# A change to a kernel

A Trainium2 kernel in raw Bass. Each change is traced through the code before it is run; then its result is given, and at the end why.

## The inputs

From the reference program:

~~~python
D_MODEL = 1024
BATCH = 1
SEQ = 256
DEPTH = 2
N_MIXERS = 2
N_META = 16
GDN_HEADS = 8
GDN_HEAD_DIM = 128
GDN_WIDTH = GDN_HEADS * GDN_HEAD_DIM
GDN_CONV = 4
CHUNK = 64
META_PAD = (-N_META) % CHUNK
SC_WIDTH = D_MODEL
SC_CONV = 3
D_FF = 2816
FFN_CONV = 3
N_LAYERS_A = (DEPTH + 1) // 2
N_LAYERS_B = DEPTH // 2
ALPHA = (2.0 * DEPTH) ** 0.25
BETA_INIT = (8.0 * DEPTH) ** -0.25
LN_EPS = 1e-5
RMS_EPS = 1e-6
L2_EPS = 1e-6
Q_BLOCK = 128
P_DIM = 256
MLA_HEADS = 8
MLA_NOPE = 64
MLA_ROPE = 32
MLA_V = 64
Q_LORA = 256
KV_LORA = 256
ROPE_BASE = 10000.0
SB_HEADS = 8
SB_DIM = 64
FOX_HEADS = 16
FOX_DIM = 64
D_FF_2 = ((-(-8 * D_MODEL // 3)) + 255) // 256 * 256
DEEPNORM_ALPHA = (2.0 * DEPTH) ** 0.25
DEEPNORM_BETA = (8.0 * DEPTH) ** -0.25
N_EVEN = (DEPTH + 1) // 2
N_ODD = DEPTH // 2
IN_A = Q_LORA + KV_LORA + MLA_ROPE
IN_B = 3 * SB_HEADS * SB_DIM
IN_C = 3 * FOX_HEADS * FOX_DIM + FOX_HEADS
MIX_A = MLA_HEADS * MLA_V + SB_HEADS * SB_DIM
def setup_inputs(seed=0):
    out = dict(first_inputs(seed))
    for name, value in second_inputs(seed + 1).items():
        if name != "x":
            out[name + "_2"] = value
    return out
def setup_inputs(seed=0):
    import zlib
    import numpy as np
    out = dict(_drawn_inputs(seed))
    spreads = {}
    factors = {'a_norm': 8.0, 'a_q_norm_2': 8.0, 'a_kv_norm_2': 8.0, 'ple_b_gate_2': 8.0}
    for name, (base, spread) in spreads.items():
        noise = np.random.default_rng([zlib.crc32(name.encode()), seed]).standard_normal(out[name].shape)
        drawn = base * np.exp(spread * noise) if base else spread * noise
        out[name] = __import__('jax').numpy.asarray(drawn.astype(out[name].dtype))
    for name, factor in factors.items():
        out[name] = (out[name] * factor).astype(out[name].dtype)
    return out
~~~

## The kernel

This version passes the check below. Parts that the changes do not touch are left out, as marked.

~~~python
from contextlib import ExitStack
import numpy as np
import concourse.bass as bass
from concourse import mybir
F32 = mybir.dt.float32
F32R = mybir.dt.float32r
ALU = mybir.AluOpType
ACT = mybir.ActivationFunctionType
AX = mybir.AxisListType.X
P = 128
D = 1024
KT = D // P
SEQ, META = 256, 16
L = SEQ + META
FF = 2816
FT = FF // P
HEADS_A = 8
CH = 128
PROB = 17
SUB = 16
ALPHA = 4.0 ** 0.25
RING = 4
# ... lines 23 to 28 left out
U = {}
NU = 0
for _n, _c in _SIZES:
    U[_n] = NU
# ... lines 33 to 57 left out
ROW_BASE = {}
# ... lines 59 to 69 left out
LAST_ORDER = [_last_order(n) for n in range(8)]
# ... lines 71 to 78 left out
def _bank_uses():
    names = ["gates", "decay1", "decay2", "decay3", "decay4", "mean", "ss_k", "rk"]
# ... lines 81 to 92 stand in the diff
SUB_BANKS = [(0, 1, 14), (2, 3, 10), (4, 5, 6), (7, 8, 9, 11, 12, 13)]
SUB_PLACE = {_j: (_b, PROB * sum(SUB - 1 - _i for _i in _js[:_n])) for _b, _js in enumerate(SUB_BANKS) for _n, _j in enumerate(_js)}
GROUPS = [slice(0, 6), slice(6, 12), slice(12, PROB)]
CHUNK = [slice(0, META), slice(META, META + CH), slice(META + CH, L)]
Q_PART = [slice(0, META + CH), slice(META + CH, L)]
PART = [slice(0, N_MIX - CH), slice(N_MIX - CH, N_MIX)]
def conv_unit(j):
    return U["kq"] + j if j < 12 else U["qv"] + j - 12
# ... lines 101 to 104 left out
def build(nc, w, h0, par, ca, cb, cs, pin, out):
    with ExitStack() as ctx:
        sems = {}
        def S(name):
            if name not in sems:
                sems[name] = ctx.enter_context(nc.semaphore(name))
            return sems[name]
        def sb(name, shape, dt=F32, where=ctx):
            return where.enter_context(nc.sbuf_tensor(name, shape, dt))
        raw = sb("raw", [P, RING, D])
        w_hi = sb("w_hi", [P, RING, D], F32R)
# ... lines 116 to 119 left out
        x_hi = sb("x_hi", [P, KT, L], F32R)
        x_lo = sb("x_lo", [P, KT, L], F32R)
# ... lines 122 to 125 left out
        negmean = sb("negmean", [P, RING])
# ... lines 127 to 134 left out
        bank = [ctx.enter_context(nc.psum_tensor(f"bank{i}", [P, 512], F32)) for i in range(8)]
        acc, misc = bank[:4], bank[4:]
# ... lines 137 to 148 left out
        with ExitStack() as gdn:
            con_g = sb("con_g", [P, NCA - 2 * P], where=gdn)
            kqv = sb("kqv", [P, 24, L], where=gdn)
            E = sb("E", [P, PROB, P], where=gdn)
            X = sb("X", [P, PROB, P], where=gdn)
# ... lines 154 to 158 left out
            packed = sb("packed", [P, 2, P], where=gdn)
# ... lines 160 to 170 left out
            col = sb("col", [P, 9, PROB], where=gdn)
            e_last = sb("e_last", [P, 8], where=gdn)
            masks = sb("masks", [P, 3, P], F32R, where=gdn)
            state1, state2 = E[:, 0:8, :], E[:, 8:16, :]
            v_new, v_new0, v_wide = T[:, 0:8, :], T[:, 16, :], T[:, 8:16, :]
            scratch = X[:, :, :].rearrange("p a n -> p (a n)")
            e_own, y_own = [scratch[:, 272 * i:272 * i + 272].rearrange("p (a n) -> p a n", n=SUB) for i in range(2)]
            BETA, NEG_G, TO_END, E_G, SS, K_SCALE, K_DEC, K_NORM, NEG_E = range(9)
        cv = sb("cv", [P, 2, N_MIX])
        sl = sb("sl", [P, 2, N_MIX])
        av = sb("av", [P, 2, N_MIX])
# ... lines 182 to 187 left out
        probT = sb("probT", [P, 2, 384])
# ... lines 189 to 217 left out
        with ExitStack() as fox:
# ... lines 219 to 221 left out
            dn = sb("dn", [P, SEQ], F32R, where=fox)
            yp_hi = sb("yp_hi", [P, KT, SEQ], F32R, where=fox)
            yp_lo = sb("yp_lo", [P, KT, SEQ], F32R, where=fox)
            v_f = sq[:, :, :].rearrange("p a n -> p (a n)")[:, 0:2048].rearrange("p (i g n) -> p i g n", i=2, g=2)
# ... lines 226 to 235 left out
        def v_banks(g):
            first = U["f_v"] + 2 * g
            return [acc[first % RING], acc[(first + 1) % RING]]
# ... lines 239 to 250 left out
        def was_read(eng, name):
            b, n = BANK_USE[name]
            eng.wait_ge(S(f"misc{b}_free"), n + 1)
# ... lines 254 to 257 left out
        def one_head(base, hd, sign=0):
# ... lines 259 to 297 left out
        def _(pe):
# ... lines 299 to 306 left out
            def panels(u0, n, N, x_set=None, x=(x_hi, x_lo)):
                def body(u, s, j, x_before=None):
                    slot = s % RING
                    start_unit(u, s)
                    for k in range(KT):
                        if x_before is not None:
                            pe.wait_ge(S("x_ready"), x_before + k + 1)
                        c = slice(k * P, k * P + P)
                        mm = three(acc[slot][:, 0:N], w_hi[:, slot, c], w_lo[:, slot, c], x[0][:, k, 0:N],
                                   x[1][:, k, 0:N], k == 0, k == KT - 1)
                    mm.then_inc(S("unit_done"), 1)
# ... lines 318 to 324 stand in the diff
                    for q, u in enumerate((u0, u0 + 1)):
                        if i == 0:
                            pe.wait_ge(S("lo_ready"), u + 1)
                            pe.wait_ge(S("acc_used"), released + q if released < u0 else u0)
                            pe.wait_ge(S("x_hi"), hi + 1)
                        elif q == 0:
                            pe.wait_ge(S("x_hi"), hi + i + 1)
                        o = acc[u % RING][:, 0:N]
                        mm = pe.matmul(o, w_hi[:, u % RING, c], x[0][:, k, 0:N], start=(i == 0), stop=False)
                        if i == q == 0 and owed[0]:
# ... lines 335 to 340 stand in the diff
                    for u in (u0, u0 + 1):
                        mm = pe.matmul(acc[u % RING][:, 0:N], w_hi[:, u % RING, c], x[1][:, k, 0:N], start=False, stop=(i == KT - 1))
                        if i == KT - 1:
                            mm.then_inc(S("unit_done"), 1)
            def pair_by_tile(u0, N, x_set, x):
                for k in range(KT):
                    pe.wait_ge(S("x_ready"), X_LO_BEFORE[x_set] + k + 1)
                    c = slice(k * P, k * P + P)
                    for u in (u0, u0 + 1):
# ... lines 350 to 352 left out
                        if k == KT - 1:
                            mm.then_inc(S("unit_done"), 1)
# ... lines 355 to 358 left out
            def variance(n, N):
                pe.wait_ge(S("sq_sum"), n + 1)
                pe.matmul(misc[0][:, 0:N], C("ones"), hs[:, 0:N], start=True, stop=True).then_inc(S("ln_var"), 1)
# ... lines 362 to 492 left out
            def decayed_q(b):
                o = take(f"qg{b}")
                for i in range(2):
                    mm = pe.matmul(o[:, 256 * i:256 * i + 256], one_head(64, 2 * b - 2 + i), two_parts(1, 64)[:, META:L], start=True, stop=True)
                mm.then_inc(filled(f"qg{b}"), 1)
# ... lines 498 to 576 left out
            pe.wait_ge(S("sub_in"), 16)
# ... lines 578 to 586 stand in the diff
                    first_product(lv, g)
# ... lines 588 to 590 left out
                if lv == 4:
                    pe.wait_ge(S("kqv_silu"), 12)
                    grams(1, 0, 8, "kq1")
                    grams(2, 0, 8, "kq2")
                elif lv == 5:
                    pe.wait_ge(S("kqv_silu"), 16)
# ... lines 597 to 601 left out
            pe.wait_ge(S("packed"), 2)
# ... lines 603 to 607 left out
            pe.matmul(o[:, 0:P], Y[:, 0, :], v_beta[:, 0, :], start=True, stop=True).then_inc(filled("vn0"), 1)
            decayed_q(2)
            turned("kt2", [kqv[:, hd, CHUNK[1]] for hd in heads_of(1)])
            for c in range(2):
                turned(f"vt{c + 1}", [kqv[:, 16 + hd, CHUNK[c + 1]] for hd in heads_of(0)])
            pe.wait_ge(S("v_spread"), 1)
            was_read(pe, "kt0")
            for i in range(2):
                o = take(f"s1.{i}")
# ... lines 617 to 632 stand in the diff
                was_read(pe, f"vn1.{i}")
                o = take(f"s2.{i}")
                for hd in heads_of(i):
                    mm = pe.matmul(o[:, quarter(hd)], k_dec[:, 1 + hd, :], v_new[:, hd, :], start=True, stop=True)
                mm.then_inc(filled(f"s2.{i}"), 1)
# ... lines 638 to 738 left out
            def softmax_heads(n, base, scores, v):
                def score(hd):
                    if base + hd >= 2:
                        pe.wait_ge(S("sm_max"), base + hd - 1)
                    scores(hd).then_inc(S("sm_scores"), 1)
                def turn(hd):
                    g = base + hd
                    pe.wait_ge(S("sm_probs"), g + 1)
                    if g >= 2:
                        pe.wait_ge(S("sm_turned_copied"), g - 1)
                    o = misc[2 + hd % 2]
                    for j in range(3):
                        mm = pe.transpose(o[:, j * P:j * P + P], prob[:, g % 2, j * P:j * P + P], C("ident"))
                    mm.then_inc(S("sm_turned"), 1)
                def times_v(hd):
                    g = base + hd
# ... lines 755 to 762 stand in the diff
                    pe.matmul(ob[rows, 0:256], v(0, hd), pT[:, 0:256], start=True, stop=False)
                    pe.matmul(ob[rows, 128:256], v(1, hd), pT[:, 256:384], start=False, stop=True).then_inc(S("pv_done"), 1)
# ... lines 765 to 772 left out
            def mla_scores(hd):
                pe.wait_ge(S("sm_max"), hd) if hd else pe.wait_ge(S("acc_used"), U["m_out"])
                scores_mla(hd).then_inc(S("sm_scores"), 1)
            def mla_turn(hd):
                pe.wait_ge(S("sm_probs"), hd + 1)
                if hd:
                    pe.wait_ge(S("sm_turned_copied"), hd)
                for j in range(3):
                    mm = pe.transpose(misc[3][:, j * P:j * P + P], prob[:, hd % 2, j * P:j * P + P], C("ident"))
                mm.then_inc(S("sm_turned"), 1)
# ... lines 783 to 836 left out
            def ffn_and_ple(i, n, up, dn, proj, gate):
# ... lines 838 to 840 left out
                pe.wait_ge(S("acc_used"), dn + 2)
# ... lines 842 to 849 stand in the diff
            pair_by_tile(U["f_f"], SEQ, "ple", (yp_hi, yp_lo))
# ... lines 851 to 853 left out
            pe.wait_ge(S("acc_used"), U["f_v"] - 2)
            tokens(U["f_v"], KT, yp_hi, yp_lo, v_banks(0))
            pe.wait_ge(S("dn_ready"), 1)
            pe.wait_ge(S("sel_set"), 1)
            pe.wait_ge(S("acc_used"), U["f_v"])
# ... lines 859 to 867 left out
        def _(act):
# ... lines 869 to 873 left out
            def row_mean(u, s):
                if s in ROW_BASE:
                    slot = loaded(u, s)
                    if ROW_BASE[s]:
                        act.wait_ge(S("w_mean"), u + (ROW_BASE[s] - s))
                    A(unused[:, :], raw[:, slot, :], ACT.Identity, scale=-1.0 / D, accum_out=negmean[:, slot:slot + 1]).then_inc(S("w_mean"), 1)
            def split(u, s):
                if s >= NU:
                    return
                slot = loaded(u, s)
                if s >= RING:
                    act.wait_ge(S("unit_done"), u - (RING - 1))
                if s in ROW_BASE:
                    act.wait_ge(S("w_mean"), u + (ROW_BASE[s] - s + 1))
                    A(w_hi[:, slot, :], raw[:, slot, :], ACT.Identity, bias=negmean[:, slot:slot + 1]).then_inc(S("hi_ready"), 1)
                else:
                    A(w_hi[:, slot, :], raw[:, slot, :], ACT.Copy).then_inc(S("hi_ready"), 1)
            def ahead(u, s):
                split(u + RING, s + RING)
                row_mean(u + (RING + 1), s + RING + 1)
# ... lines 894 to 951 left out
            act.wait_ge(S("unit_done"), 1)
# ... lines 953 to 964 left out
            def first_tap(j):
                u = conv_unit(j)
                act.wait_ge(S("unit_done"), u + 1)
                if j >= 2:
                    act.wait_ge(S("kqv_silu"), j - 1)
                A(conv_a[:, j % 2, :], acc[u % RING][:, 0:L], ACT.Copy, scale=one_of(j * 4 + 3, "a_conv")).then_inc(S("tap0"), 1)
                if j < 23:
# ... lines 972 to 981 stand in the diff
            def conv_units(j0, n):
# ... lines 983 to 986 left out
            act.dma_start(T[:, 0:SUB - 1, :], cs).then_inc(S("sub_in"), 16)
# ... lines 988 to 1016 left out
            def z_unit(u, i):
                act.wait_ge(S("unit_done"), u + 1)
# ... lines 1019 to 1028 left out
            def scaled(name, dst, kind, which):
                o = bank_of(act, name)
                for i, (j, p) in enumerate(which):
                    a = A(dst[:, j, :], o[:, P * i:P * i + P], ACT.Copy, scale=col[:, kind, p:p + 1])
# ... lines 1033 to 1038 stand in the diff
            scaled("vt0", v_beta, K_NORM, [(0, 0)])
            o = bank_of(act, "vn0")
            A(v_new0, o[:, 0:P], ACT.Copy).then_inc(freed("vn0"), 1)
            keys(1)
            o = bank_of(act, "s1.0")
            A(state1[:, 0:4, :], o[:, :].rearrange("p (a n) -> p a n", a=4), ACT.Copy).then_inc(freed("s1.0"), 1)
            o = bank_of(act, "o0")
# ... lines 1046 to 1051 stand in the diff
            def new_values(c):
                for i in range(2):
# ... lines 1054 to 1061 left out
            for i in range(2):
                o = bank_of(act, f"o1.{i}")[:, :].rearrange("p (a n) -> p a n", a=4)
                A(sq[:, 4 * i:4 * i + 4, META - OFF_MIX:PART[0].stop], o, ACT.Square)
                A(kqv[:, 4 * i:4 * i + 4, CHUNK[1]], o, ACT.Copy).then_inc(freed(f"o1.{i}"), 1)
# ... lines 1066 to 1081 left out
            def up_phase(u0, N, conv):
                base = ups[0] * FT
# ... lines 1084 to 1217 left out
            A(v_s[:, 1, :], misc[1][:, :], ACT.Copy).then_inc(S("acc_used"), 2)
            act.wait_ge(S("unit_done"), U["m_ukn"] + 1)
            split(U["m_out"], U["m_out"])
            for j in range(2):
                u = U["m_uq"] + j
                act.wait_ge(S("unit_done"), u + 1)
# ... lines 1224 to 1227 left out
            def exponents(g):
                act.wait_ge(S("sm_max"), g + 1)
                act.wait_ge(S("sm_turned"), g - 1)
# ... lines 1231 to 1234 left out
            def softmax_heads(n, base, ob):
                for hd in range(n):
                    g = base + hd
                    if hd >= 2:
# ... lines 1239 to 1244 stand in the diff
                act.wait_ge(S("sm_turned"), g + 1)
                if g >= 2:
                    act.wait_ge(S("pv_done"), pv(g - 1))
                A(probT[:, g % 2, :], misc[2 + hd % 2][:, 0:384], ACT.Copy).then_inc(S("sm_turned_copied"), 1)
# ... lines 1249 to 1252 left out
            def o_high(m, ob, pvs):
                act.wait_ge(S("pv_done"), pvs)
                A(x_hi[:, ob + m, 0:SEQ], acc[m % 4][:, 0:SEQ], ACT.Copy).then_inc(S("x_hi"), 1)
            def mla_exp(hd):
                act.wait_ge(S("sm_max"), hd + 1)
                if hd >= 2:
                    act.wait_ge(S("sm_turned"), hd - 1)
# ... lines 1260 to 1270 stand in the diff
            def sb_soft(hd):
# ... lines 1272 to 1275 left out
                A(z, misc[hd % 2][:, 0:384], ACT.Abs).then_inc(S("sb_abs"), 1)
# ... lines 1277 to 1280 left out
            def sb_att(hd):
# ... lines 1282 to 1284 left out
                A(att_s[:, hd % 2, :], misc[hd % 2][:, 0:384], ACT.Exp).then_inc(S("sb_att"), 1)
            def sb_high(m):
                act.wait_ge(S("sb_pv"), 2 * m + 2)
                A(x_hi[:, 4 + m, 0:SEQ], acc[m % 2][:, 0:SEQ], ACT.Copy).then_inc(S("x_hi"), 1)
            sb_soft(0)
            act.wait_ge(S("unit_done"), U["m_ukv"] + 1)
            A(v_m[:, 0, :], misc[2][:, :], ACT.Copy)
            A(v_m[:, 1, :], misc[3][:, :], ACT.Copy).then_inc(S("acc_used"), 4)
            for i in range(9):
                if i + 1 < 8:
                    sb_soft(i + 1)
# ... lines 1296 to 1313 stand in the diff
                act.wait_ge(S("ple_h"), k + 1)
                A(yp_hi[:, k, 0:SEQ], h[:, k, 0:SEQ], ACT.Copy).then_inc(S("x_hi"), 1)
            def ffn_and_ple(i, n, up, dn, proj, gate):
# ... lines 1317 to 1320 left out
                for j in range(2):
                    u = proj + j
                    act.wait_ge(S("unit_done"), u + 1)
# ... lines 1324 to 1357 left out
            for j in range(16):
# ... lines 1359 to 1377 left out
                elif j == 3:
                    act.wait_ge(S("f_act"), 2)
                    A(fl[0:16, 1, :], fl[0:16, 1, :], ACT.Ln, bias=1.0).then_inc(S("f_act"), 1)
                elif j == 9:
                    act.wait_ge(S("dcum"), 1)
                    act.wait_ge(S("fox_zero"), 1)
# ... lines 1384 to 1399 stand in the diff
            ffn_and_ple(1, 7, U["up3"], U["down3"], U["proj1"], U["gate1"])
        @block.vector
        def _(dve):
# ... lines 1403 to 1409 left out
            def split(u, s):
                if s >= NU:
                    return
                slot = s % RING
                dve.wait_ge(S("hi_ready"), u + 1)
                if s in ROW_BASE:
                    V.scalar_tensor_tensor(out=w_lo[:, slot, :], in0=raw[:, slot, :], scalar=negmean[:, slot:slot + 1], in1=w_hi[:, slot, :].bitcast(F32), op0=ALU.add, op1=ALU.subtract).then_inc(S("lo_ready"), 1)
                else:
                    V.tensor_tensor(w_lo[:, slot, :], raw[:, slot, :], w_hi[:, slot, :].bitcast(F32), ALU.subtract).then_inc(S("lo_ready"), 1)
            def ahead(u, s):
                split(u + RING - 1, s + RING - 1)
# ... lines 1421 to 1487 left out
            def conv(j):
                taps(j)
                ahead(conv_unit(j), conv_unit(j))
            def taps(j):
                u = conv_unit(j)
                a, c = acc[u % RING], conv_a[:, j % 2, :]
                dve.wait_ge(S("tap0"), j + 1)
                for n in range(1, 4):
                    if n > 1:
                        dve.wait_ge(S("taps"), j * 2 + (n - 1))
                    v = V.scalar_tensor_tensor(out=c[:, n:L], in0=a[:, 0:L - n], scalar=one_of(j * 4 + (3 - n), "a_conv"), in1=c[:, n:L], op0=ALU.mult, op1=ALU.add)
                    v.then_inc(S("taps" if n < 3 else "taps_done"), 1)
# ... lines 1500 to 1505 stand in the diff
            link(V.tensor_tensor(gt[low, 2, :], gt[low, 2, :], gt[low, 1, :], ALU.add))
            link(V.tensor_scalar(gt[low, 2, :], gt[low, 2, :], exp_a[low, :], -1.0, ALU.mult, ALU.mult))
# ... lines 1508 to 1524 stand in the diff
                link(V.tensor_copy(hi, src))
                return V.tensor_tensor(lo, src, hi.bitcast(F32), ALU.subtract)
            def of_heads(kind):
                return col[:, kind, 1:PROB].rearrange("p (h c) -> p c h", c=2)
# ... lines 1529 to 1544 left out
            V.tensor_scalar(last_g[64:72, :], con[64:72, CA["ident"] + 64:CA["ident"] + 72], rows_b[64:72, CHUNK[1].stop - 1:CHUNK[1].stop], None, ALU.mult).then_inc(S("rk_set"), 1)
# ... lines 1546 to 1598 left out
            dve.sem_inc(S("own_inverse"), 1)
            for g in (0, 2):
                n = GROUPS[g].stop - GROUPS[g].start
                V.tensor_tensor(by_block(Y[:, GROUPS[g], :]), y_own[:, GROUPS[g], :].unsqueeze(2).to_broadcast([P, n, 8, SUB]), block_of(n), ALU.mult).then_inc(S("y_set"), 1)
# ... lines 1603 to 1616 left out
            for lv in LEVELS:
                for g in range(3):
                    masked(lv, g)
                for j in range(4 * lv - 4, 4 * lv - 1):
                    conv(j)
                if lv == 6:
                    taps(4 * lv - 1)
                for g in range(3):
# ... lines 1625 to 1633 stand in the diff
                    with_decay(2, "kq2", QK)
                elif lv == 5:
                    with_decay(0, "kq0", QK)
                    with_decay(3, "kq3", QK)
                    with_decay(4, "kq4", QK)
            def decayed(b):
                o = bank_of(dve, f"qg{b}")
                q = kqv[:, 8 + 2 * b - 2:8 + 2 * b, META:L]
                V.tensor_tensor(q, q, o[:, :].rearrange("p (a n) -> p a n", a=2), ALU.mult).then_inc(freed(f"qg{b}"), 1)
            def values(v):
# ... lines 1644 to 1647 left out
            def q_sums(part):
                o = bank_of(dve, f"ss_q{part}")
                cols = Q_PART[part]
                V.tensor_scalar(q_eps[:, cols], o[top, 0:cols.stop - cols.start], 1e-6 * P, 1e-12 * P, ALU.mult, ALU.add).then_inc(freed(f"ss_q{part}"), 1)
            decayed(1)
            decayed(2)
            was_read(dve, "vn0")
            V.tensor_tensor(v_wide, v_new0.unsqueeze(1).to_broadcast([P, 8, P]), C("heads").unsqueeze(2).to_broadcast([P, 8, P]), ALU.mult).then_inc(S("v_spread"), 1)
            dve.wait_ge(S("k_norm"), 1)
            values(1)
# ... lines 1658 to 1665 stand in the diff
                for i in range(2):
                    for v in (3, 4) if i else (1, 2):
                        was_read(dve, f"vt{v}")
                    o = bank_of(dve, f"ks{c}.{i}")
                    for n, hd in enumerate(range(4 * i, 4 * i + 4)):
                        p = problem(hd, c - 1)
# ... lines 1672 to 1683 stand in the diff
                for n, hd in enumerate(range(4 * i, 4 * i + 4)):
                    v = V.scalar_tensor_tensor(out=state2[:, hd, :], in0=state1[:, hd, :], scalar=e_last[:, hd:hd + 1], in1=o[:, P * n:P * n + P], op0=ALU.mult, op1=ALU.add)
                v.then_inc(freed(f"s2.{i}"), 1)
            residual(2)
            was_read(dve, "ss_q0")
            def variance_rows(part):
                o = bank_of(dve, f"ss{part}")
                cols = PART[part]
                V.scalar_tensor_tensor(out=o_rows[:, cols], in0=o[top, 0:cols.stop - cols.start], scalar=1.0 / P, in1=q_eps[:, OFF_MIX + cols.start:OFF_MIX + cols.stop],
                                       op0=ALU.mult, op1=ALU.add).then_inc(S("o_var"), 1)
# ... lines 1694 to 1701 left out
            for i in range(2):
                was_read(dve, f"o1.{i}")
# ... lines 1704 to 1709 stand in the diff
                V.scalar_tensor_tensor(out=r[:, 4 * i:4 * i + 4, PART[1]], in0=acc[i][:, :].rearrange("p (a n) -> p a n", a=4), scalar=par_col("a_norm", 0), in1=z_gate[:, 4 * i:4 * i + 4, PART[1]],
                                       op0=ALU.mult, op1=ALU.mult).then_inc(S("o2_scaled"), 1)
            for i, hds in enumerate((slice(0, 3), slice(3, 6), slice(6, 8))):
                n = PART[0].stop * (hds.stop - hds.start)
# ... lines 1714 to 1720 stand in the diff
            dve.sem_inc(S("o_gated"), 1)
            one_over_rows(1)
            dve.wait_ge(S("x_hi_early"), 1)
            V.tensor_tensor(x_lo[:, :, PART[0]], r[:, :, PART[0]], x_hi[:, :, PART[0]].bitcast(F32), ALU.subtract)
# ... lines 1725 to 1728 left out
            for i in range(2):
                x_hi_n[0] += 4
                dve.wait_ge(S("x_hi"), x_hi_n[0])
                V.tensor_tensor(x_lo[:, 4 * i:4 * i + 4, PART[1]], r[:, 4 * i:4 * i + 4, PART[1]], x_hi[:, 4 * i:4 * i + 4, PART[1]].bitcast(F32), ALU.subtract).then_inc(S("x_ready"), 4)
            ups = [0]
            def up_phase(u0, N, conv):
                base = ups[0] * FT
                cbase = sum(up_conv[:ups[0]]) * FT
                def second_half(gate, u, s, j):
                    times_rstd(gate, u + 1, s + 1, N).then_inc(S("ffn_tg"), 1)
                    dve.wait_ge(S("ffn_tg"), j + (base + 1))
                    dve.sem_inc(S("acc_used"), 1)
                def pair(u, s, j, last=False):
                    par = (s - u0) // 2 % 2
                    M = N - 2 if conv is not None else N
                    t, gate = tu[:, par, :], tg[:, par, :]
                    times_rstd(t, u, s, N).then_inc(S("ffn_tu"), 1)
                    dve.wait_ge(S("ffn_tu"), j + (base + 1))
                    dve.sem_inc(S("acc_used"), 1)
# ... lines 1748 to 1788 left out
                dve.sem_inc(S("acc_used"), 1)
# ... lines 1790 to 1792 left out
                dve.sem_inc(S("acc_used"), 1)
# ... lines 1794 to 1803 left out
                dve.sem_inc(S("acc_used"), 1)
# ... lines 1805 to 1883 left out
                V.scalar_tensor_tensor(out=lo[odd, g + 1, :], in0=o[64:128, 0:SEQ], scalar=c, in1=hi[64:128, g + 1, :].bitcast(F32), op0=ALU.mult, op1=ALU.subtract).then_inc(S("acc_used"), 1)
# ... lines 1885 to 1937 left out
            def mla_max(hd):
                pb = hd % 2
                dve.wait_ge(S("sm_scores"), hd + 1)
                if hd >= 2:
                    dve.wait_ge(S("sm_exp"), hd - 1)
                for cols, j in ((slice(0, 128), 0), (slice(128, 384), 1)):
                    v = V.tensor_tensor_reduce(out=smx[:, pb, cols], in0=misc[2][:, cols], in1=CBv("mla_mask")[:, cols], scale=-96.0 ** -0.5, scalar=3.0e38, op0=ALU.add, op1=ALU.min, accum_out=stat[:, pb, 0, j:j + 1])
                v.then_inc(S("sm_max"), 1)
# ... lines 1946 to 1951 left out
            def sb_remains(hd):
# ... lines 1953 to 1955 left out
                V.scalar_tensor_tensor(out=rem_s[:, hd % 2, :], in0=misc[hd % 2][:, 0:384], scalar=0.0, in1=smx[:, 2 + hd % 2, :], op0=ALU.max, op1=ALU.add).then_inc(S("sb_rem"), 1)
            mixed_n = [0]
            def mixed_low(tile, bank):
                x_hi_n[0] += 1
                dve.wait_ge(S("x_hi"), x_hi_n[0])
                V.tensor_tensor(x_lo[:, tile, 0:SEQ], bank[:, 0:SEQ], x_hi[:, tile, 0:SEQ].bitcast(F32), ALU.subtract).then_inc(S("o_split"), 1)
# ... lines 1962 to 1978 stand in the diff
                    mixed_low(i // 2 - 1, acc[2 + (i // 2 - 1) % 2])
# ... lines 1980 to 1982 left out
            def ffn_and_ple(i, n, up, dn, proj, gate):
# ... lines 1984 to 1989 left out
                def gated(m):
# ... lines 1991 to 1994 left out
                    V.tensor_tensor(h[:, m, 0:SEQ], h[:, m, 0:SEQ], g, ALU.add).then_inc(S("ple_h"), 1)
                def low_of(k):
                    if i == 0:
                        dve.wait_ge(S("x_hi"), X_HI_BEFORE["ple"] + k + 1)
# ... lines 1999 to 2031 left out
                V.scalar_tensor_tensor(out=lo[odd, g + 1, :], in0=o[64:128, 0:SEQ], scalar=c, in1=hi[64:128, g + 1, :].bitcast(F32), op0=ALU.mult, op1=ALU.subtract).then_inc(S("acc_used"), 1)
# ... lines 2033 to 2056 left out
        def _(pool):
            pool.sem_inc(S("a_ready"), 2)
            G = nc.gpsimd
            def squares(n, N):
                order = LAST_ORDER[n]
# ... lines 2062 to 2076 left out
            def add_up(c, j, N):
                if j:
                    pool.wait_ge(S("h_added"), 7 * c + j)
                a = G.tensor_tensor(hs[:, 0:N], (hs if j else h[:, 0])[:, 0:N], h[:, j + 1, 0:N], ALU.add)
                a.then_inc(S("h_added"), 1)
                if j == KT - 2:
                    pool.wait_ge(S("h_added"), 7 * c + 7)
                    pool.sem_inc(S("h_sum"), 1)
# ... lines 2085 to 2093 left out
            def low_parts(i, n, N, M):
                for j in range(FT):
# ... lines 2096 to 2103 left out
                    for a in range(2 * j - KT, min(2 * j - KT + 2, KT - 1)) if KT // 2 <= j < KT else ():
                        add_up(2 * i + 1, a, N)
                    if 13 <= j < 13 + KT:
                        centre(2 * i + 1, j - 13, N)
            for half in range(2):
                pool.wait_ge(S(f"h0_in{half}"), 16)
# ... lines 2110 to 2117 stand in the diff
            G.tensor_copy(masks[:, 1, :], C("causal"))
            G.tensor_copy(pick[:, :], C("pick"))
            G.tensor_copy(masks[:, 2, :], C("meta")).then_inc(S("masks_set"), 1)
# ... lines 2121 to 2126 stand in the diff
            was_read(pool, "ss_k")
            def square_q(j):
                pool.wait_ge(S("kqv_silu"), 8 + j + 1)
                G.tensor_tensor(sq[:, j, :], kqv[:, 8 + j, :], kqv[:, 8 + j, :], ALU.mult).then_inc(S("q_squared"), 1)
# ... lines 2131 to 2137 left out
            def z_low(i):
                u = U["z"] + i
                pool.wait_ge(S("hi_ready"), u + 1)
                pool.wait_ge(S("lo_ready"), u)
                G.tensor_tensor(w_lo[:, u % RING, :], raw[:, u % RING, :], w_hi[:, u % RING, :].bitcast(F32), ALU.subtract).then_inc(S("lo_ready"), 1)
# ... lines 2143 to 2145 left out
            G.tensor_tensor(by_block(Y[:, GROUPS[1], :]), y_own[:, GROUPS[1], :].unsqueeze(2).to_broadcast([P, 6, 8, SUB]), block_of(6), ALU.mult).then_inc(S("y_mid_set"), 1)
            pool.wait_ge(S("y_set"), 2)
# ... lines 2148 to 2150 left out
                square_q(j)
# ... lines 2152 to 2158 stand in the diff
            for k in range(KT):
# ... lines 2160 to 2168 left out
            for k in range(4, KT):
                pool.wait_ge(S("ln_times"), k - 3)
                G.tensor_scalar(h[:, k, 0:SEQ], r[:, k, 0:SEQ], par_col("ln_g3", k), par_col("ln_b3", k), ALU.mult, ALU.add).then_inc(S("ln_h"), 1)
            G.memset(q_sl[:, :, :].bitcast(F32), 0.0).then_inc(S("q_sl_zero"), 1)
            for k in range(4):
                pool.wait_ge(S("ln_scaled"), k + 1)
                G.tensor_scalar(h[:, k, 0:SEQ], r[:, k, 0:SEQ], par_col("ln_b3", k), None, ALU.add).then_inc(S("ln_h"), 1)
# ... lines 2176 to 2252 left out
    for hd in range(16):
# ... lines 2254 to 2320 left out
def _parameters(v):
# ... lines 2322 to 2325 left out
    conv = v["a_conv"][0]
# ... lines 2327 to 2366 left out
~~~

## The check

Each version is built for the chip and then run in the instruction-level simulator with its race detector on. The run must end, and the outputs must be finite and agree with the reference within bounds. A version can fail by a data race, a semaphore race, a deadlock, NaN or inf, wrong values, a read of memory that it has not written, or a refusal by the build. The simulator fills memory that was never written with NaN and refuses most reads of bytes that still belong to an earlier tile. The race detector takes semaphore waits and drains, with what follows from them, as order. Queue order serves between TensorE's matmuls and transposes, except in the row-tile case below; on another engine it does not order a compute instruction's write after an earlier compute instruction's read, whatever the distance. It also counts as data races, when nothing orders them, two engines on one PSUM bank and 32-partition quadrant, reads included; two matmuls from different row tiles of one tiling mode into one bank and quadrant; and two Pool instructions in which different Q7 cores both read or both write the same 16 partitions, the cores being counted from each operand's start partition. A wait on an engine's compute instruction covers its earlier compute instructions. Most reads of SBUF or PSUM bytes last written under another tensor's name are refused, padding included.

## Change 1, to the kernel above

~~~diff
--- before.py
+++ after.py
@@ -81,12 +81,12 @@
     names += [f"kk{b}" for b in range(5)]
     names += [f"u{b}" for b in range(4)] + [f"xb{n}" for n in range(5)]
     extra = {4: ["kq1", "kq2"], 5: ["kq0", "kq3", "kq4"],
-             6: ["kt0", "kt1", "vt0", "qg1", "vn0", "qg2", "kt2", "vt1", "vt2", "s1.0", "s1.1", "o0", "qg3", "qg4", "vt3", "vt4"]}
+             6: ["kt0", "kt1", "vt0", "qg1", "vn0", "qg2", "kt2", "vt1", "vt2", "s1.0", "s1.1", "o0", "vt3", "vt4"]}
     for lv in LEVELS:
         names += [f"mx{lv}.{g}" for g in range(3)]
         names += [f"{n}{lv}.{g}" for g in range(3) for n in (("xt", "ty") if lv < 6 else ("ty",))]
         names += extra[lv]
-    names += ["ks1.0", "ks1.1", "ss_q0", "vn1.0", "vn1.1", "o1.0", "o1.1", "s2.0", "s2.1"]
+    names += ["ks1.0", "ks1.1", "qg3", "qg4", "ss_q0", "vn1.0", "vn1.1", "o1.0", "o1.1", "s2.0", "s2.1"]
     names += ["ks2.0", "ks2.1", "ss0", "vn2.0", "vn2.1", "ss_q1", "sp0.0", "sp0.1", "sp0.2", "ss1", "sp1.0", "sp1.1"]
     return {n: (i % 4, i // 4) for i, n in enumerate(names)}
 BANK_USE = _bank_uses()
@@ -318,7 +318,7 @@
                 if x_set is not None:
                     body(u0, u0, 0, X_LO_BEFORE[x_set])
                 units(pe, u0 + (x_set is not None), n - (x_set is not None), body)
-            def first_pair(u0, N, x_set, order, released, x=(x_hi, x_lo)):
+            def first_pair(u0, N, x_set, order, released, x=(x_hi, x_lo), between=None):
                 hi, lo = X_HI_BEFORE[x_set], X_LO_BEFORE[x_set]
                 for i, k in enumerate(order):
                     c = slice(k * P, k * P + P)
@@ -335,6 +335,8 @@
                             mm.then_inc(S("unit_done"), 1)
                             owed[0] = 0
                         pe.matmul(o, w_lo[:, u % RING, c], x[0][:, k, 0:N], start=False, stop=False)
+                    if i == 2 and between is not None:
+                        variance(*between)
                 for i, k in enumerate(order):
                     pe.wait_ge(S("x_ready"), lo + i + 1)
                     c = slice(k * P, k * P + P)
@@ -578,9 +580,13 @@
             for b in range(4):
                 sub_rows(b)
             panels(z0 + 5, 3, L)
-            pe.wait_ge(S("y_set"), 2)
-            pe.wait_ge(S("y_mid_set"), 1)
             for n in range(5):
+                if n == 0:
+                    pe.wait_ge(S("y_set"), 1)
+                elif n == 1:
+                    pe.wait_ge(S("y_mid_set"), 1)
+                elif n == 3:
+                    pe.wait_ge(S("y_set"), 2)
                 turned(f"xb{n}", [Y[:, p, :] for p in range(4 * n, min(4 * n + 4, PROB))])
             for lv in LEVELS:
                 for g in range(3):
@@ -617,16 +623,18 @@
                 pe.matmul(o[:, 0:512], k_dec[:, 0, :], v_wide[:, 4 * i:4 * i + 4, :], start=True, stop=True).then_inc(filled(f"s1.{i}"), 1)
             o = take("o0")
             pe.matmul(o[:, 0:P], v_new0, QK[:, 0, :], start=True, stop=True).then_inc(filled("o0"), 1)
-            decayed_q(3)
-            decayed_q(4)
             for c in range(2):
                 turned(f"vt{c + 3}", [kqv[:, 16 + hd, CHUNK[c + 1]] for hd in heads_of(1)])
             k_times_state(1, state1)
+            decayed_q(3)
+            decayed_q(4)
             pe.wait_ge(S("q_squared"), 8)
             square_sums("ss_q0", Q_PART[0])
             for g in range(1, 3):
                 was_read(pe, f"ty6.{g}")
             solved(1)
+            for b in range(1, 5):
+                was_read(pe, f"qg{b}")
             now = q_times_state(1, state1)
             for i in range(2):
                 was_read(pe, f"kt{i + 1}")
@@ -755,8 +763,8 @@
                     pe.wait_ge(S("sm_turned_copied"), g + 1)
                     rows = slice(64 * (hd % 2), 64 * (hd % 2) + 64)
                     ob = acc[(hd // 2) % 4]
-                    if hd == 0:
-                        pe.wait_ge(S("acc_used"), U["f_out"] if base else U["m_out"])
+                    if hd in (0, 2):
+                        pe.wait_ge(S("acc_used"), U["f_out"] - (4 if hd == 0 else 0))
                     if hd % 2 == 0 and hd >= 8:
                         pe.wait_ge(S("o_split"), o_base[0] + hd // 2 - 3)
                     pT = probT[:, g % 2, :]
@@ -842,8 +850,7 @@
                 four(proj, p_hi[:, i], p_lo[:, i], proj_out(gate, 0))
                 pe.wait_ge(S("acc_used"), dn + 4)
                 four(proj + 1, p_hi[:, i], p_lo[:, i], proj_out(gate, 1))
-                first_pair(gate, SEQ + 2, f"ln{n}", LAST_ORDER[n], dn + 5)
-                variance(n, SEQ)
+                first_pair(gate, SEQ + 2, f"ln{n}", LAST_ORDER[n], dn + 5, between=(n, SEQ))
                 pe.wait_ge(S("acc_used"), gate)
                 panels(gate + 2, 6, SEQ + 2)
             ffn_and_ple(0, 5, U["up2"], U["down2"], U["proj0"], U["gate0"])
@@ -972,10 +979,6 @@
                     split(u + RING, u + RING)
                     if j < 22:
                         row_mean(u + (RING + 1), u + RING + 1)
-                else:
-                    row_mean(u + RING, u + RING)
-                    split(u + RING, u + RING)
-                    row_mean(u + (RING + 1), u + RING + 1)
             def silu(j):
                 act.wait_ge(S("taps_done"), j + 1)
                 A(kqv[:, j, :], conv_a[:, j % 2, :], ACT.Silu).then_inc(S("kqv_silu"), 1)
@@ -1033,6 +1036,8 @@
                 a.then_inc(freed(name), 1)
             def keys(i):
                 scaled(f"kt{i + 1}", k_dec, K_DEC, [(1 + hd, problem(hd, 0)) for hd in range(4 * i, 4 * i + 4)])
+            act.wait_ge(S("kqv_silu"), 24)
+            A(packed[:, 1, :].rearrange("p (a n) -> p a n", a=8), kqv[:, 16:24, CHUNK[0]], ACT.Copy).then_inc(S("packed"), 1)
             scaled("kt0", k_dec, K_DEC, [(0, 0)])
             keys(0)
             act.wait_ge(S("k_norm"), 1)
@@ -1046,6 +1051,10 @@
             meta = o[:, 0:P].rearrange("p (a n) -> p a n", a=8)[:, :, OFF_MIX:META]
             A(kqv[:, 0:8, OFF_MIX:META], meta, ACT.Copy).then_inc(freed("o0"), 1)
             act.preload_act_table_set("sqrt_and_others")
+            last = conv_unit(23)
+            row_mean(last + RING, last + RING)
+            split(last + RING, last + RING)
+            row_mean(last + RING + 1, last + RING + 1)
             def deviation_of(part):
                 act.wait_ge(S("o_var"), part + 1)
                 A(o_rows[:, PART[part]], o_rows[:, PART[part]], ACT.Sqrt).then_inc(S("o_std"), 1)
@@ -1239,6 +1248,10 @@
                         exponents(g)
                     if hd >= 1:
                         after(g - 1, hd - 1, ob)
+                    if hd == 1:
+                        values_copied(1)
+                    elif hd == 4:
+                        ahead(U["f_v"] + 7, U["f_v"] + 7)
                 after(base + n - 1, n - 1, ob)
                 o_high(n // 2 - 1, ob, pv(base + n))
             def after(g, hd, ob):
@@ -1260,11 +1273,6 @@
                 pb = hd % 2
                 A(prob[:, pb, 0:128], smx[:, pb, 0:128], ACT.Exp, bias=stat[:, pb, 0, 0:1], scale=-1.0, accum_out=stat[:, pb, 1, 0:1])
                 A(prob[:, pb, 128:384], smx[:, pb, 128:384], ACT.Exp, bias=stat[:, pb, 0, 1:2], scale=-1.0, accum_out=stat[:, pb, 1, 1:2]).then_inc(S("sm_exp"), 1)
-            def mla_copy(hd):
-                act.wait_ge(S("sm_turned"), hd + 1)
-                if hd >= 2:
-                    act.wait_ge(S("pv_done"), hd - 1)
-                A(probT[:, hd % 2, :], misc[3][:, 0:384], ACT.Copy).then_inc(S("sm_turned_copied"), 1)
             def mla_high(m):
                 act.wait_ge(S("pv_done"), 2 * m + 2)
                 A(x_hi[:, m, 0:SEQ], acc[2 + m % 2][:, 0:SEQ], ACT.Copy).then_inc(S("x_hi"), 1)
@@ -1296,18 +1304,14 @@
                 if i < 8:
                     mla_exp(i)
                     sb_att(i)
-                if 1 <= i < 4:
+                if 1 <= i < 5:
                     row_mean(U["m_out"] + i, U["m_out"] + i)
-                    split(U["m_out"] + i, U["m_out"] + i)
-                if i == 4:
-                    row_mean(U["m_out"] + 4, U["m_out"] + 4)
-                if i:
-                    mla_copy(i - 1)
                 if i >= 2 and i % 2 == 0:
                     sb_high(i // 2 - 1)
                 if i >= 3 and i % 2:
                     mla_high(i // 2 - 1)
             mla_high(3)
+            act.wait_ge(S("hi_ready"), U["m_out"] + RING)
             x_hi_n[0] += 8
             layer_norm(4, SEQ)
             def y_copy(k):
@@ -1384,16 +1388,21 @@
                     A(dn[0:16, :], fl[0:16, 4, :], ACT.Copy).then_inc(S("dn_hi"), 1)
                 elif j == 10:
                     mean_read(6, SEQ)
+            def values_copied(g):
+                act.wait_ge(S("unit_done"), U["f_v"] + 4 * g + 4)
+                act.wait_ge(S("acc_used"), U["f_v"] + 4 * g)
+                for half in range(2):
+                    A(v_f[:, half, g, :], v_banks(g)[half][:, :], ACT.Copy).then_inc(S("acc_used"), 2)
             for g in range(2):
                 for j in range(4):
                     u = U["f_v"] + 4 * g + j
-                    act.wait_ge(S("unit_done"), u + 1)
-                    ahead(u, u)
+                    if g == 0 or j < 3:
+                        act.wait_ge(S("unit_done"), u + 1)
+                        ahead(u, u)
                     if g == 1 and j < 2:
                         exponents(8 + j)
-                act.wait_ge(S("acc_used"), U["f_v"] + 4 * g)
-                for half in range(2):
-                    A(v_f[:, half, g, :], v_banks(g)[half][:, :], ACT.Copy).then_inc(S("acc_used"), 2)
+                if g == 0:
+                    values_copied(0)
             softmax_heads(16, 8, 0)
             x_hi_n[0] += 8
             layer_norm(6, SEQ)
@@ -1500,6 +1509,7 @@
                 dve.wait_ge(S("taps_done"), j + 1)
                 dve.sem_inc(S("acc_used"), 1)
             ahead(U["ba"], U["ba"])
+            ahead(conv_unit(0), conv_unit(0))
             dve.wait_ge(S("gate_act"), 5)
             link(V.tensor_scalar(gt[low, 2, :], ba[low, 0:L], one_of(0, "dt_bias")[low], 0.0, ALU.add, ALU.max))
             dve.sem_inc(S("acc_used"), 1)
@@ -1508,17 +1518,19 @@
             for c in range(3):
                 v = V.tensor_tensor_scan(gt[low, 0, CHUNK[c]], C("ones", low, CHUNK[c].stop - CHUNK[c].start), gt[low, 2, CHUNK[c]], 0.0, ALU.mult, ALU.add)
             link(v)
-            conv(0)
+            taps(0)
+            ahead(conv_unit(1), conv_unit(1))
             V.tensor_copy(rows_a[64:96, :], gt[64:96, 0, :])
             V.tensor_copy(rows_r[64:96, 0, :], gt[64:96, 0, :])
             for c in range(3):
                 v = V.tensor_scalar(rows_a[96:128, CHUNK[c]], gt[96:128, 0, CHUNK[c]], -1.0, gt[96:128, 0, CHUNK[c].stop - 1:CHUNK[c].stop], ALU.mult, ALU.add)
             link(v)
             V.tensor_tensor(rows_r[96:128, 0, :], gt[64:96, 0, :], rows_r[64:96, 0, :].bitcast(F32), ALU.subtract).then_inc(S("g_parts"), 1)
-            conv(1)
+            taps(1)
+            ahead(conv_unit(2), conv_unit(2))
             dve.wait_ge(S("gate_act"), 6)
             spread(wide_a, slice(0, P), rows_a).then_inc(S("rows_set"), 1)
-            conv(2)
+            taps(2)
             conv(3)
             def halves(dst, i, base, src):
                 hi, lo = rows_r[base:base + 8, i, dst], rows_r[base + 32:base + 40, i, dst]
@@ -1625,9 +1637,7 @@
                     if lv < 6:
                         updated(lv, g, "xt", X, 0)
                     updated(lv, g, "ty", Y, 1)
-                if lv == 6:
-                    ahead(conv_unit(23), conv_unit(23))
-                else:
+                if lv < 6:
                     conv(4 * lv - 1)
                 if lv == 4:
                     with_decay(1, "kq1", QK)
@@ -1658,8 +1668,6 @@
             values(2)
             o = bank_of(dve, "s1.1")
             V.tensor_copy(state1[:, 4:8, :], o[:, :].rearrange("p (a n) -> p a n", a=4)).then_inc(freed("s1.1"), 1)
-            decayed(3)
-            decayed(4)
             values(3)
             values(4)
             def residual(c):
@@ -1672,12 +1680,15 @@
                         v = V.scalar_tensor_tensor(out=v_beta[:, p, :], in0=o[:, P * n:P * n + P], scalar=col[:, NEG_E, p:p + 1], in1=v_beta[:, p, :], op0=ALU.mult, op1=ALU.add)
                     v.then_inc(freed(f"ks{c}.{i}"), 1)
             residual(1)
+            decayed(3)
+            decayed(4)
             q_sums(0)
             for i in range(2):
                 taps_of = prm[:, PC[f"f_conv{i}"]:PC[f"f_conv{i}"] + 3 * FT].rearrange("p (j n) -> p j n", n=3)
                 total = fsum[:, i * FT:i * FT + FT]
                 link(V.tensor_tensor(total, taps_of[:, :, 0], taps_of[:, :, 1], ALU.add))
                 link(V.tensor_tensor(total, total, taps_of[:, :, 2], ALU.add))
+            ahead(conv_unit(23), conv_unit(23))
             was_read(dve, "s1.0")
             for i in range(2):
                 o = bank_of(dve, f"s2.{i}")
@@ -1704,6 +1715,7 @@
             was_read(dve, "o0")
             link(V.scalar_tensor_tensor(out=r[:, :, PART[0]], in0=kqv[:, 0:8, OFF_MIX:CHUNK[1].stop], scalar=par_col("a_norm", 0), in1=z_gate[:, :, PART[0]], op0=ALU.mult, op1=ALU.mult))
             one_over_rows(0)
+            q_sums(1)
             for i in range(2):
                 dve.wait_ge(S("o2_done"), i + 1)
                 dve.wait_ge(S("o_squared"), i + 1)
@@ -1714,7 +1726,6 @@
                 o = bank_of(dve, f"sp0.{i}")
                 v = V.tensor_tensor(r[:, hds, PART[0]], r[:, hds, PART[0]], o[:, 0:n].rearrange("p (a n) -> p a n", n=PART[0].stop), ALU.mult)
                 v.then_inc(freed(f"sp0.{i}"), 1)
-            q_sums(1)
             was_read(dve, "ss_q1")
             variance_rows(1)
             was_read(dve, "sp0.2")
@@ -1962,17 +1973,31 @@
                 mixed_n[0] += 1
                 dve.wait_ge(S("o_split"), mixed_n[0])
                 dve.sem_inc(S("x_ready"), 1)
+            def mla_copy(hd):
+                dve.wait_ge(S("sm_turned"), hd + 1)
+                if hd >= 2:
+                    dve.wait_ge(S("pv_done"), hd - 1)
+                V.tensor_copy(probT[:, hd % 2, :], misc[3][:, 0:384]).then_inc(S("sm_turned_copied"), 1)
+            def row_high(i):
+                u = U["m_out"] + i
+                dve.wait_ge(S("unit_done"), u - (RING - 1))
+                dve.wait_ge(S("w_mean"), ROW_BASE[u] + 1)
+                V.tensor_scalar(w_hi[:, u % RING, :], raw[:, u % RING, :], negmean[:, u % RING:u % RING + 1], None, ALU.add).then_inc(S("hi_ready"), 1)
             sb_remains(0)
             mla_max(0)
             for i in range(9):
                 if i + 1 < 8:
                     sb_remains(i + 1)
+                if i:
+                    mla_copy(i - 1)
                 if i < 8:
                     mla_norm(i)
+                if i + 1 < 8:
+                    mla_max(i + 1)
                 if 1 <= i < 4:
                     ahead(U["m_ukn"] + i, U["m_ukn"] + i)
-                if i + 1 < 8:
-                    mla_max(i + 1)
+                if 2 <= i < 5:
+                    row_high(i - 1)
                 if i >= 2 and i % 2 == 0:
                     mixed_low(4 + i // 2 - 1, acc[(i // 2 - 1) % 2])
                 if i >= 3 and i % 2:
@@ -2110,8 +2135,6 @@
             for k in (4, 6):
                 pool.wait_ge(S("x_hi"), k // 2 + 1)
                 G.tensor_tensor(x_lo[:, k:k + 2, :], h[:, k:k + 2, :], x_hi[:, k:k + 2, :].bitcast(F32), ALU.subtract).then_inc(S("x_low"), 1)
-            for j in range(KT - 1):
-                add_up(0, j, L)
             pool.wait_ge(S("con_in"), 16)
             pool.wait_ge(S("con_g_in"), 16)
             G.tensor_copy(masks[:, 0, :], C("ident"))
@@ -2121,6 +2144,9 @@
             for j in range(HEADS_A):
                 pool.wait_ge(S("kqv_silu"), j + 1)
                 G.tensor_tensor(sq[:, j, :], kqv[:, j, :], kqv[:, j, :], ALU.mult).then_inc(S("k_squared"), 1)
+                for a in (2 * j, 2 * j + 1) if j < 4 else ():
+                    if a < KT - 1:
+                        add_up(0, a, L)
             def pack(i, j0):
                 G.tensor_copy(packed[:, i, :].rearrange("p (a n) -> p a n", a=8), kqv[:, j0:j0 + 8, CHUNK[0]]).then_inc(S("packed"), 1)
             pack(0, 0)
@@ -2152,7 +2178,6 @@
             for j in range(KT):
                 centre(0, j, L)
             pool.wait_ge(S("kqv_silu"), 24)
-            pack(1, 16)
             squares(0, N_MIX)
             low_parts(0, 0, N_MIX, N_FFN0)
             squares(1, N_FFN0)
~~~

### Trace

1. The hunks in order.
- `_bank_uses`: `qg3`, `qg4` move behind `ks1.1`, so the four misc banks rotate differently.
- `first_pair`: gains `between`, a `variance` call at i == 2 (`misc[0]`).
- `xb{n}`: the waits on `y_set` and `y_mid_set` are split by n.
- PE: `decayed_q(3)`, `decayed_q(4)` follow `k_times_state(1)`, and four `was_read` are added.
- `times_v`: waits on `acc_used` at hd 0 and 2.
- `ffn_and_ple`: uses `between`.
- ACT `first_tap`: the j == 23 branch goes, and its three calls come back after the `o0` copy.
- ACT makes `packed[:, 1]`; Pool's `pack(1, 16)` goes.
- FOX: `values_copied(1)` and one `ahead` move into `softmax_heads`.
- MLA: `mla_copy` moves from ACT to DVE, and the high parts of `m_out`+1..3 become DVE `row_high`.
- DVE: `ahead` calls are separated from `taps`; `decayed(3/4)`, `q_sums(1)`, `ahead(conv_unit(23))` move.
- Pool: `add_up(0, …)` goes between the squares.

2. Bank rotation. New names run `vt2, s1.0, s1.1, o0, vt3, vt4, ks1.0, ks1.1, qg3, qg4, ss_q0, vn1.0`. PE issues vt3, vt4, ks1.*, qg3, qg4, ss_q0, solved(1): the same order. Four back, `qg3` reuses `vt3`'s bank (freed by `values(3)`), `qg4` that of `vt4`, `ss_q0` that of `ks1.0`. DVE runs values(3), values(4), residual(1), decayed(3), decayed(4), q_sums(0), so every free precedes its need. The four `was_read(pe, f"qg{b}")` put the decayed q before `q_times_state`.

3. `xb`. n = 0 turns problems 0..3, all in group 0 (`y_set` 1). n = 1 turns 4..7 (groups 0 and 1), n = 2 turns 8..11 (group 1), both after `y_mid_set`. n = 3 starts at 12, group 2, after `y_set` 2. Each source is written before its read.

4. `between`. `variance` waits on `sq_sum`. Could that block the pair? The sum of the squares comes from Pool, and the printed lines give it no wait on the pair's products. `misc[0]` is not an acc bank, so the open acc groups keep their bits. No fault is visible here.

5. `packed`. ACT waits for its own `kqv_silu` 24, writes 8 × 16 = 128 columns and increments; PE waits for 2, one each from Pool and ACT. But Pool's `pack(1, 16)` stood behind its `square_q(j)` loop, so PE's `packed` 2 formerly also covered those reads of `kqv[:, 8 + j]`. Now `decayed(b)` overwrites `q` after only `filled(qg…)`, and the printed `q_squared` 8 wait comes after `decayed_q`. Is anything else ordering them? Lines 603 to 607 and parts of Pool are left out, so a race on q is possible but not settled.

6. The `conv_unit(23)` moves. Let last be that unit. DVE `ahead` splits last+3, whose high part comes from `first_tap(22)`. ACT's delayed `split(last + RING)` waits for `unit_done` last+1, which PE meets in the levels. Nothing printed needs these sooner. The other separated `ahead` calls use high parts split by ACT one unit earlier.

7. FOX. `values_copied(0)` brings `acc_used` to f_v+4 = f_out-4, which hd 0 waits for; hd 2 waits for f_out. ACT runs `values_copied(1)` at hd == 1, right after `after(8, 0)`, so hd 2 is not starved. Is `acc[0]` in group 0's pair? That needs f_v % 4 to be 0 or 3; the sizes are left out, so this stays open. Heads 8 to 15, using group 1 of v, come after the f_out wait.

8. `mla_copy` on DVE. At trip i it copies head i-1, whose turn needs `sm_probs` i from `mla_norm(i-1)` in the trip before. For hd 2, `pv_done` 1 frees the first `probT` slot. VectorE may read PSUM `misc[3]` and write SBUF `probT`, and `mla_turn` waits for the copy before reusing the bank. That ordering holds.

9. `row_high`. It waits `unit_done` u-3 and `w_mean` `ROW_BASE[u] + 1`, the same conditions as ACT's `split` with s = u. Who supplies `hi_ready`? ACT's `split(U["m_out"], U["m_out"])` gives m_out+1. ACT's loop no longer splits; DVE must give m_out+2, +3, +4, and ACT waits for `U["m_out"] + RING` afterwards.

10. Now the unit distance. ACT does `act.wait_ge(S("unit_done"), U["m_ukn"] + 1)` and then `split(U["m_out"], …)`. By the ACT pattern, completion of unit u allows the split of u+RING, and that split itself waits for m_out-3. ACT then visits two `m_uq` units and `m_ukv`. By sizes: the nope keys 256 × 512 are one unit of 1024 columns, the queries 256 × 768 two, the values one. So m_out = m_ukn + 4.

11. DVE trips by hand, with `ahead(u)` = `split(u + 3)`.
- i = 1: `ahead(m_ukn + 1)` splits m_ukn+4 = m_out and waits for `hi_ready` m_out+1, given by ACT.
- i = 2: `sb_remains(3)`, `mla_copy(1)`, `mla_norm(2)`, `mla_max(3)`, then `ahead(m_ukn + 2)` splits m_out+1 and waits for `hi_ready` m_out+2.
- Also i = 2, but later: `if 2 <= i < 5: row_high(i - 1)` is `row_high(1)`, which makes the high part of m_out+1 and the increment to m_out+2.

The wait stands ahead of its only producer on the same queue. Could ACT supply the count? The old loop's `split(U["m_out"] + i, …)` is the deleted line, and an extra split in the left-out lines would have miscounted `hi_ready` in the passing version. So nothing raises it. DVE stops, then PE stops on `sb_rem`, and ACT stops behind PE.

12. i = 3 would repeat the fault: m_out+2 needed before `row_high(2)`. Correction check: were m_out five units past m_ukn, trip 3 would need only `row_high(1)` and would run; but step 10's ACT wait and the range 1..3 of `ahead`, covering exactly the units before m_out, speak for four.

13. Pool `add_up`. j = 0..3 makes a = 0..6, seven additions, the same count; the `h_added` chain stays ordered, and `h_sum` follows the seventh. It moves behind `k_squared` work, which needs only the silus.

14. Weighing. The possible q race of step 5 would come earlier in the run but hangs on unseen lines. The VectorE queue waiting for its own later `row_high(1)` follows from printed lines on every schedule. The forecast is a deadlock in the MLA loop at trip i = 2.

Verdict before the run: it deadlocks (chance of passing: 9 in 100).

### Result

The version failed with a data race.

~~~text
RaceCondition: Single-core race (core 0)
WRITE(X) without proper synchronization with prior op READ(X) which is Pool instruction #39, but this WRITE is only synchronized with Pool instructions through #37.
Prior Instruction I-14624 :  PL TensorTensor wait:S[own_inverse]>=1 out=[dt.float32@Y_set+768:[[2176, 128], [1, 768]]] in=[dt.float32@X_set+368:[[2176, 128], [16, 6], [0, 8], [1, 16]], dt.float32@con_g_set+128:[[843, 128], [0, 6], [1, 8], [0, 16]]] op=AluOpType.mult  update:S[y_mid_set]++1
Current Instruction I-8309 : ACT Activation wait:S[misc1_filled]>=5 out=[dt.float32@X_set:[[2176, 128], [1, 512]]] in=[dt.float32@bank5_set:[[512, 128], [1, 512]], 0, 1, 0] func=ActivationFunctionType.Copy  update:S[misc1_free]++1
~~~

## Trying a fix

Activation I-8309 writes X columns 0 to 511 from bank5, likely the `xb0` copy, while Pool I-14624, which raises `y_mid_set`, may still read X from column 368. That is 272 + 6 * 16: group 1 of `y_own`, a view of X. Step 3 checked only the sources in Y. `y_own` spans columns 272 to 543, so `xb0` and `xb1` overwrite parts awaited under `y_mid_set` 1 and `y_set` 2; the split `if n == 0` waits set this off. Both waits must precede `xb0`; PE is the printed place. The same slip: without Pool's `pack(1, 16)`, `packed` 2 no longer covers `square_q` reads before `decayed(1)`; DVE needs `q_squared` 8. Step 11's deadlock also remains: `row_high(i - 1)` must precede `ahead`.

~~~diff
--- before.py
+++ after.py
@@ -581,11 +581,7 @@
                 sub_rows(b)
             panels(z0 + 5, 3, L)
+            pe.wait_ge(S("y_set"), 2)
+            pe.wait_ge(S("y_mid_set"), 1)
             for n in range(5):
-                if n == 0:
-                    pe.wait_ge(S("y_set"), 1)
-                elif n == 1:
-                    pe.wait_ge(S("y_mid_set"), 1)
-                elif n == 3:
-                    pe.wait_ge(S("y_set"), 2)
                 turned(f"xb{n}", [Y[:, p, :] for p in range(4 * n, min(4 * n + 4, PROB))])
             for lv in LEVELS:
@@ -1660,4 +1656,5 @@
                 cols = Q_PART[part]
                 V.tensor_scalar(q_eps[:, cols], o[top, 0:cols.stop - cols.start], 1e-6 * P, 1e-12 * P, ALU.mult, ALU.add).then_inc(freed(f"ss_q{part}"), 1)
+            dve.wait_ge(S("q_squared"), 8)
             decayed(1)
             decayed(2)
@@ -1995,8 +1992,8 @@
                 if i + 1 < 8:
                     mla_max(i + 1)
+                if 2 <= i < 5:
+                    row_high(i - 1)
                 if 1 <= i < 4:
                     ahead(U["m_ukn"] + i, U["m_ukn"] + i)
-                if 2 <= i < 5:
-                    row_high(i - 1)
                 if i >= 2 and i % 2 == 0:
                     mixed_low(4 + i // 2 - 1, acc[(i // 2 - 1) % 2])
~~~

Every reader of `y_own` finishes before PE fills `xb0`, so the copy follows them. DVE's wait for `q_squared` 8 orders the decay of q after Pool's squares, which the old `packed` wait also covered, so it should not block. With `row_high(1)` ahead of its split, `hi_ready` reaches m_out+2 in time. Remaining risk: `acc[0]` in FOX rests on f_v modulo 4, and the left-out MLA order on PE may clash with `mla_copy`. Chance of passing: 66 in 100.

The patched version passed the check.

The run confirms that the blamed race is gone; the patched version was not run on a chip. The restored PE waits cure it but give up the staged `xb` waits. The printed names settle that I-8309 is the `xb0` copy: `misc1_filled` 5 is the fifth use of `misc[1]`, entry 17 of `_bank_uses` counted from 0. "Both waits must precede `xb0`" holds only for this layout, and only for the copy into X, not for PE's transposes: placing `y_own` at the end of X would keep the stages, if no left-out line uses those columns at that time. The q and MLA hunks were not tested alone, and both faults rest on left-out lines, the place of `decayed_q(1)` and the unit sizes, so the try states them too firmly; waiting for `q_squared` 8 is more than `decayed(1)` needs, since it touches two heads.

## Why change 1 failed

Order between engines exists only through semaphores, and a wait kept for a source can also be what orders a later overwriting of a buffer that the awaited instruction reads. Before the change, PE's waits ahead of every `xb` put every later copy behind all reads of `y_own`. The Trainium skill's architecture page calls unsynchronised concurrent access to one memory a real hazard, so the result on a chip can be wrong: ACT may replace `y_own` before Pool reads it.

The trace in hindsight. Step 3 is where the trace failed, by omission. Its close, "Each source is written before its read", holds, but tests only that Y exists before the transposes; the step assumed that the removed waits protected nothing else. The printed alias line places `y_own` inside X, and `updated(lv, g, "xt", X, 0)` shows X as the partner of Y, the likely home of the transposes. Comparing the columns of the two would have exposed the conflict.

Step 5 found a possible race on q but left it open; the printed `decayed` has no `q_squared` wait. The patched version adds one before `decayed(1)`. Steps 10 and 11 derive a deadlock that holds on the printed lines if `m_out` is four units past `m_ukn`, which step 10 infers because the unit sizes are left out; the patched version calls `row_high(i - 1)` before `ahead` and lacks it. Neither was reported in the failing run, which stopped at the race on X, and no run tested either alone. Step 14 ranked the deadlock first for lack of the X race, and its "follows from printed lines on every schedule" is too strong, since the distance of four units is inferred.

To carry over. When a wait is split, removed or moved later, or its increment moves to another engine, list every buffer its increments protected, including aliases that the consumer's downstream copy overwrites, and compare the ranges for each trip; where they overlap, that wait or some other order must remain.
